# Rescheduling the rotary half-swap of the differential keys on the vector engine, from the end of the dk projection into the query up-projection turns

A Trainium2 kernel in raw Bass, reviewed for correctness before it was run.

## The reference

~~~python
import math
import jax, jax.numpy as jnp
from jax import lax
import numpy as np
D_MODEL = 1024
BATCH = 1
SEQ = 256
DEPTH = 2
N_META = 16
Q_BLOCK = 128
ROPE_THETA = 500000.0
RMS_EPS = 1e-6
MLA_HEADS = 8
MLA_NOPE = 64
MLA_ROPE = 32
MLA_V = 64
MLA_Q_RANK = 384
MLA_KV_RANK = 256
DIFF_HEADS = 4
DIFF_DH = 64
DIFF_ROPE = DIFF_DH // 4
D_FF = -(-(8 * D_MODEL) // (3 * 256)) * 256
COL_Q_LAT = MLA_Q_RANK
COL_KV_LAT = MLA_KV_RANK
COL_K_ROPE = MLA_ROPE
COL_DIFF_Q = DIFF_HEADS * 2 * DIFF_DH
COL_DIFF_K = DIFF_HEADS * 2 * DIFF_DH
COL_DIFF_V = DIFF_HEADS * 2 * DIFF_DH
COL_GATE_A = D_MODEL
COL_GATE_B = D_MODEL
IN_COLS = COL_Q_LAT + COL_KV_LAT + COL_K_ROPE + COL_DIFF_Q + COL_DIFF_K + COL_DIFF_V + COL_GATE_A + COL_GATE_B
SPLIT_POINTS = (
    COL_Q_LAT,
    COL_Q_LAT + COL_KV_LAT,
    COL_Q_LAT + COL_KV_LAT + COL_K_ROPE,
    COL_Q_LAT + COL_KV_LAT + COL_K_ROPE + COL_DIFF_Q,
    COL_Q_LAT + COL_KV_LAT + COL_K_ROPE + COL_DIFF_Q + COL_DIFF_K,
    COL_Q_LAT + COL_KV_LAT + COL_K_ROPE + COL_DIFF_Q + COL_DIFF_K + COL_DIFF_V,
    COL_Q_LAT + COL_KV_LAT + COL_K_ROPE + COL_DIFF_Q + COL_DIFF_K + COL_DIFF_V + COL_GATE_A,
)
kernel_name = "hybrid_mla_diffattn_gated_block"
def rms_norm(x, gain):
    xf = x.astype(jnp.float32)
    y = xf * lax.rsqrt(jnp.mean(xf * xf, axis=-1, keepdims=True) + RMS_EPS)
    return y.astype(x.dtype) * gain.astype(x.dtype)
def rope_tables(length, rot_dim, dtype):
    inv = ROPE_THETA ** (-jnp.arange(0, rot_dim, 2, dtype=jnp.float32) / rot_dim)
    ang = jnp.arange(length, dtype=jnp.float32)[:, None] * inv[None, :]
    return jnp.cos(ang).astype(dtype), jnp.sin(ang).astype(dtype)
def apply_rope(t, cos, sin):
    half = cos.shape[-1]
    c = cos[None, :, None, :]
    s = sin[None, :, None, :]
    t1, t2, rest = t[..., :half], t[..., half:2 * half], t[..., 2 * half:]
    return jnp.concatenate([t1 * c - t2 * s, t2 * c + t1 * s, rest], axis=-1)
def to_query_blocks(t):
    b, l, h, d = t.shape
    return t.reshape(b, l // Q_BLOCK, Q_BLOCK, h, d).transpose(1, 0, 3, 2, 4)
def from_query_blocks(t):
    nb, b, h, qb, d = t.shape
    return t.transpose(1, 0, 3, 2, 4).reshape(b, nb * qb, h * d)
def causal_probs(qb, k, start, scale):
    s = jnp.einsum('bhqd,bhkd->bhqk', qb, k).astype(jnp.float32) * scale
    qpos = start + jnp.arange(qb.shape[2])
    kpos = jnp.arange(k.shape[2])
    mask = kpos[None, :] <= qpos[:, None]
    s = jnp.where(mask[None, None], s, -jnp.inf)
    return jax.nn.softmax(s, axis=-1)
def causal_attention(q, k, v, scale):
    kt = k.transpose(0, 2, 1, 3)
    vt = v.transpose(0, 2, 1, 3)
    qblocks = to_query_blocks(q)
    starts = jnp.arange(qblocks.shape[0]) * Q_BLOCK
    def one_block(args):
        qb, start = args
        p = causal_probs(qb, kt, start, scale)
        return jnp.einsum('bhqk,bhkd->bhqd', p.astype(vt.dtype), vt)
    return from_query_blocks(lax.map(one_block, (qblocks, starts)))
def causal_diff_attention(q1, k1, q2, k2, v, lam, scale):
    k1t = k1.transpose(0, 2, 1, 3)
    k2t = k2.transpose(0, 2, 1, 3)
    vt = v.transpose(0, 2, 1, 3)
    q1b = to_query_blocks(q1)
    q2b = to_query_blocks(q2)
    starts = jnp.arange(q1b.shape[0]) * Q_BLOCK
    def one_block(args):
        qa, qc, start = args
        p = causal_probs(qa, k1t, start, scale) - lam * causal_probs(qc, k2t, start, scale)
        return jnp.einsum('bhqk,bhkd->bhqd', p.astype(vt.dtype), vt)
    out = lax.map(one_block, (q1b, q2b, starts))
    nb, b, h, qb, d = out.shape
    return out.transpose(1, 0, 3, 2, 4).reshape(b, nb * qb, h, d)
def setup_inputs(seed: int = 0) -> dict:
    key = jax.random.key(seed)
    ks = jax.random.split(key, 20)
    f32 = jnp.float32
    def w(k, shape, fan_in):
        return jax.random.normal(k, shape, f32) * (fan_in ** -0.5)
    def gain(k, shape):
        return 1.0 + 0.02 * jax.random.normal(k, shape, f32)
    return {
        "x": jax.random.normal(ks[0], (BATCH, SEQ, D_MODEL), f32),
        "meta_tokens": jax.random.normal(ks[1], (N_META, D_MODEL), f32),
        "norm_mix_pre": gain(ks[2], (DEPTH, D_MODEL)),
        "norm_mix_post": gain(ks[3], (DEPTH, D_MODEL)),
        "norm_ffn_pre": gain(ks[4], (DEPTH, D_MODEL)),
        "norm_ffn_post": gain(ks[5], (DEPTH, D_MODEL)),
        "w_in": w(ks[6], (DEPTH, D_MODEL, IN_COLS), D_MODEL),
        "mla_q_norm": gain(ks[7], (DEPTH, MLA_Q_RANK)),
        "mla_kv_norm": gain(ks[8], (DEPTH, MLA_KV_RANK)),
        "mla_w_uq": w(ks[9], (DEPTH, MLA_Q_RANK, MLA_HEADS * (MLA_NOPE + MLA_ROPE)), MLA_Q_RANK),
        "mla_w_ukv": w(ks[10], (DEPTH, MLA_KV_RANK, MLA_HEADS * (MLA_NOPE + MLA_V)), MLA_KV_RANK),
        "w_o_mla": w(ks[11], (DEPTH, MLA_HEADS * MLA_V, D_MODEL), MLA_HEADS * MLA_V),
        "diff_lambda": 0.1 * jax.random.normal(ks[12], (DEPTH, 4, DIFF_DH), f32),
        "diff_subln": gain(ks[13], (DEPTH, 2 * DIFF_DH)),
        "w_o_diff": w(ks[14], (DEPTH, DIFF_HEADS * 2 * DIFF_DH, D_MODEL), DIFF_HEADS * 2 * DIFF_DH),
        "w_out": w(ks[15], (DEPTH, D_MODEL, D_MODEL), D_MODEL),
        "w_gate_up": w(ks[16], (DEPTH, D_MODEL, 2 * D_FF), D_MODEL),
        "w_down": w(ks[17], (DEPTH, D_FF, D_MODEL), D_FF),
    }
def reference(x, meta_tokens, norm_mix_pre, norm_mix_post, norm_ffn_pre, norm_ffn_post,
              w_in, mla_q_norm, mla_kv_norm, mla_w_uq, mla_w_ukv, w_o_mla,
              diff_lambda, diff_subln, w_o_diff, w_out, w_gate_up, w_down):
    dt = x.dtype
    b, s, d = x.shape
    length = s + N_META
    l_pad = -(-length // Q_BLOCK) * Q_BLOCK
    meta = jnp.broadcast_to(meta_tokens.astype(dt)[None], (b, N_META, d))
    r = jnp.concatenate([meta, x, jnp.zeros((b, l_pad - length, d), dt)], axis=1)
    cos_mla, sin_mla = rope_tables(l_pad, MLA_ROPE, dt)
    cos_dif, sin_dif = rope_tables(l_pad, DIFF_ROPE, dt)
    mla_scale = 1.0 / math.sqrt(MLA_NOPE + MLA_ROPE)
    diff_scale = 1.0 / math.sqrt(DIFF_DH)
    for layer in range(DEPTH):
        h = rms_norm(r, norm_mix_pre[layer])
        proj = h @ w_in[layer].astype(dt)
        (q_lat, kv_lat, k_pe, dq, dk, dv, g_a, g_b) = jnp.split(proj, SPLIT_POINTS, axis=-1)
        c_q = rms_norm(q_lat, mla_q_norm[layer])
        qa = (c_q @ mla_w_uq[layer].astype(dt)).reshape(b, l_pad, MLA_HEADS, MLA_NOPE + MLA_ROPE)
        qa = jnp.concatenate([qa[..., :MLA_NOPE], apply_rope(qa[..., MLA_NOPE:], cos_mla, sin_mla)], axis=-1)
        c_kv = rms_norm(kv_lat, mla_kv_norm[layer])
        kva = (c_kv @ mla_w_ukv[layer].astype(dt)).reshape(b, l_pad, MLA_HEADS, MLA_NOPE + MLA_V)
        k_nope, va = kva[..., :MLA_NOPE], kva[..., MLA_NOPE:]
        k_rope = apply_rope(k_pe[:, :, None, :], cos_mla, sin_mla)
        ka = jnp.concatenate(
            [k_nope, jnp.broadcast_to(k_rope, (b, l_pad, MLA_HEADS, MLA_ROPE))], axis=-1)
        out_a = causal_attention(qa, ka, va, mla_scale) @ w_o_mla[layer].astype(dt)
        qd = apply_rope(dq.reshape(b, l_pad, DIFF_HEADS * 2, DIFF_DH), cos_dif, sin_dif)
        kd = apply_rope(dk.reshape(b, l_pad, DIFF_HEADS * 2, DIFF_DH), cos_dif, sin_dif)
        qd = qd.reshape(b, l_pad, DIFF_HEADS, 2, DIFF_DH)
        kd = kd.reshape(b, l_pad, DIFF_HEADS, 2, DIFF_DH)
        vd = dv.reshape(b, l_pad, DIFF_HEADS, 2 * DIFF_DH)
        lam_init = 0.8 - 0.6 * math.exp(-0.3 * layer)
        lp = diff_lambda[layer].astype(jnp.float32)
        lam = (jnp.exp(jnp.sum(lp[0] * lp[1])) - jnp.exp(jnp.sum(lp[2] * lp[3])) + lam_init)
        od = causal_diff_attention(qd[..., 0, :], kd[..., 0, :], qd[..., 1, :], kd[..., 1, :],
                                   vd, lam, diff_scale)
        od = rms_norm(od, diff_subln[layer]) * (1.0 - lam_init)
        out_b = od.reshape(b, l_pad, DIFF_HEADS * 2 * DIFF_DH) @ w_o_diff[layer].astype(dt)
        mix = (jax.nn.sigmoid(g_a) * out_a + jax.nn.sigmoid(g_b) * out_b) @ w_out[layer].astype(dt)
        r = r + rms_norm(mix, norm_mix_post[layer])
        h = rms_norm(r, norm_ffn_pre[layer])
        gu = h @ w_gate_up[layer].astype(dt)
        ff = (jax.nn.silu(gu[..., :D_FF]) * gu[..., D_FF:]) @ w_down[layer].astype(dt)
        r = r + rms_norm(ff, norm_ffn_post[layer])
    return r[:, N_META:N_META + s, :]
_drawn_inputs = setup_inputs
def setup_inputs(seed=0):
    import zlib
    import numpy as np
    out = dict(_drawn_inputs(seed))
    spreads = {}
    factors = {'norm_ffn_post': 3.379,
     'mla_q_norm': 8.0,
     'mla_kv_norm': 7.302,
     'diff_lambda': 8.0,
     'diff_subln': 7.788}
    for name, (base, spread) in spreads.items():
        noise = np.random.default_rng([zlib.crc32(name.encode()), seed]).standard_normal(out[name].shape)
        drawn = base * np.exp(spread * noise) if base else spread * noise
        out[name] = __import__('jax').numpy.asarray(drawn.astype(out[name].dtype))
    for name, factor in factors.items():
        out[name] = (out[name] * factor).astype(out[name].dtype)
    return out
~~~

## The kernel before

This version passed the check below.

Parts that the change does not touch are left out, as marked.

~~~python
import concourse.bass as bass
from concourse import mybir
from contextlib import ExitStack
import math
import numpy as np
P = 128
D_MODEL, SEQ, DEPTH, N_META = 1024, 256, 2, 16
TOK = SEQ + N_META
MLA_HEADS, NOPE, ROPE, MLA_V = 8, 64, 32, 64
Q_RANK, KV_RANK = 384, 256
DIFF_HEADS, DIFF_DH = 4, 64
DIFF_ROPE = DIFF_DH // 4
D_FF = -(-(8 * D_MODEL) // (3 * 256)) * 256
THETA, EPS = 500000.0, 1e-6
MLA_SCALE = 1.0 / math.sqrt(NOPE + ROPE)
DIFF_SCALE = 1.0 / math.sqrt(DIFF_DH)
LAM_INIT = [0.8 - 0.6 * math.exp(-0.3 * l) for l in range(DEPTH)]
MASKED = -1e30
KC = D_MODEL // P
QC, KVC = Q_RANK // P, KV_RANK // P
FC = D_FF // P
HW = NOPE + ROPE
DOWN_SPLIT = (6, 6, 5, 5)
SLOT = 8 * P
RING, RAW, AHEAD, BANKS = 8, 4, 6, 4
HI_AHEAD = AHEAD + 1
CH = [(0, 16), (16, 144), (144, 272)]
KEYS = [(0, 128), (128, 256), (256, 272)]
B0, B1, A0, A1 = 0, 272, 272, 416
HEAD_SUMS = 448
UNITS = DIFF_HEADS + MLA_HEADS
MAPS = 2 * DIFF_HEADS + MLA_HEADS
# ... lines 33 to 36 left out
NORMS = 7
PRE_MIX, NQ, NKV, NDIFF, POST_MIX, PRE_FFN, POST_FFN = range(NORMS)
PE_ADDS = {PRE_MIX, POST_MIX, PRE_FFN, POST_FFN}
LAST_NORM = NORMS * DEPTH - 1
CHUNKS = {PRE_MIX: KC, NQ: QC, NKV: KVC, POST_MIX: KC, PRE_FFN: KC, POST_FFN: KC}
ENDS = {"lat": [1] * 6, "dq": [1] * 4, "dk": [1] * 4, "dv": [1] * 4, "uq": [2, 2, 2], "ukv": [4, 4],
        "gate": [1] * 16, "oa": [2] * 4, "ob": [2] * 4, "out": [1] * 8, "gu": [1] * (2 * FC),
        "down": [0, 0, 0, 1] * KC}
TURNS = [("uq", 0), ("dv", 0), ("uq", 1), ("dv", 1), ("uq", 2), ("dv", 2), ("ukv", 0), ("dv", 3), ("ukv", 1)]
O_DQ = Q_RANK + KV_RANK + ROPE
O_DK = O_DQ + DIFF_HEADS * 2 * DIFF_DH
O_DV = O_DK + DIFF_HEADS * 2 * DIFF_DH
O_G = O_DV + DIFF_HEADS * 2 * DIFF_DH
G_MIXPRE, G_MIXPOST, G_FFNPRE, G_FFNPOST, G_Q, G_KV, G_SUB = 0, 8, 16, 24, 32, 35, 37
GAINS = 38
C_ID, C_MASK, C_MASKM, C_COSD, C_SIND, C_COSM, C_SINM = 0, 128, 256, 512, 784, 1056, 1328
C_ALL = 1600
class Plan:
    def __init__(self):
# ... lines 56 to 58 left out
        for l in range(DEPTH):
            order = [(n, i) for n in ("lat", "dq", "dk") for i in range(len(ENDS[n]))] + TURNS
            order += [(n, i) for n in ("gate", "oa", "ob", "out", "gu", "down") for i in range(len(ENDS[n]))]
            for name, i in order:
# ... lines 63 to 75 left out
        for l in range(DEPTH):
            for k in range(NORMS):
                if k in CHUNKS:
                    K = l * NORMS + k
# ... lines 80 to 87 left out
def build_trunk(nc: bass.Bass, xT, weights, gains, lam_in, consts, outT):
    f32, f32r, bf16 = mybir.dt.float32, mybir.dt.float32r, mybir.dt.bfloat16
    ALU, ACT, AX = mybir.AluOpType, mybir.ActivationFunctionType, mybir.AxisListType
    plan = Plan()
    ctx = ExitStack()
    with ctx:
# ... lines 94 to 132 left out
        (maskmb,), _ = place(gates_last_at, [("maskmb", [16, 256], bf16)])
        rot = {"dq": b_t, "dk": gates[:, 8:12, :], "uq": gates[:, 6:8, :]}
        q_rot = gates[:, 4:6, :]
        krope = dv_t[:, 0, :]
# ... lines 137 to 159 left out
        ps = [ctx.enter_context(nc.psum_tensor(f"bank{i}", [P, 512], f32)) for i in range(8)]
        def sem(name):
            return ctx.enter_context(nc.semaphore(name))
# ... lines 163 to 167 left out
        hi_ready, lo_ready = sem("hi_ready"), sem("lo_ready")
        pe_done, tile_free = sem("pe_done"), sem("tile_free")
        dve_step = sem("dve_step")
        warm_ready, const_ready, lam_ready, lam_exp = sem("warm_ready"), sem("const_ready"), sem("lam_ready"), sem("lam_exp")
# ... lines 172 to 174 left out
        lat_ready_hi, lat_ready_lo = sem("lat_hi_ready"), sem("lat_lo_ready")
        rope_in, rope_done, kr_ready, k_copied, q_placed = (sem(n) for n in ("rope_in", "rope_done", "kr_ready", "k_copied", "q_placed"))
        v_ready, v_copied = sem("v_ready"), sem("v_copied")
        meta_half, meta_scores, meta_shift, meta_exp, meta_probs, meta_pt, meta_copied = (sem(n) for n in ("meta_half", "meta_scores", "meta_shift", "meta_exp", "meta_probs", "meta_pt", "meta_copied"))
# ... lines 179 to 231 left out
        def _(act):
# ... lines 233 to 291 left out
            for l in range(DEPTH):
                t0, K0 = T0(l), NORMS * l
                S = lambda name, i=0: plan.slot[l, name, i]
                TL = lambda name, i=0: plan.tile[l, name, i]
# ... lines 296 to 298 left out
                for i in range(6):
                    split(S("lat") + i + HI_AHEAD)
                    if i == 5:
                        continue
                    c0 = t0 if i < QC else 0
                    act.wait_ge(tile_free, TL("lat") + i + 1)
                    if l and i == 0:
                        act.wait_ge(pt_ready, UNITS * l)
                    act.activation(lat_hi[:, i, c0:], lat[:, i % 2, c0:], ACT.Copy,
                                   scale=gain[:, l, G_Q + i:G_Q + i + 1]).then_inc(lat_ready_hi, 1)
                    if i < QC:
                        square(K0 + NQ, i, lat[:, i % 2, c0:], c0)
                    else:
                        square(K0 + NKV, i - QC, lat[:, i % 2, c0:], c0)
                if l == 0:
                    act.wait_ge(lam_ready, 1)
                    act.activation(lam_e, lamp, ACT.Exp).then_inc(lam_exp, 1)
                for i in range(4):
                    split(S("dq") + i + HI_AHEAD)
                root(K0 + NQ, 7, Q_RANK, t0)
                root(K0 + NKV, 6, KV_RANK, 0)
                act.wait_ge(rope_done, 4 * l + 1)
                act.activation(k_t[64:96, :, :], krope[64:96, None, :].to_broadcast([32, MLA_HEADS, TOK]), ACT.Copy).then_inc(kr_ready, 1)
                for n in range(S("dq") + 4, S("dk") + 4):
                    split(n + HI_AHEAD)
                for st, i in TURNS:
# ... lines 325 to 329 left out
                    if st == "ukv":
                        for h in range(4 * i, 4 * i + 4):
                            act.wait_ge(tile_free, TL("ukv", h) + 1)
                            act.activation(k_t[0:64, h, :], kv_t[0:64, h, :], ACT.Copy).then_inc(k_copied, 1)
                def v_evac(g):
# ... lines 335 to 388 left out
                for q in range(4):
                    act.wait_ge(tile_free, TL("gate") + 4 * q + 4)
                    act.activation(gates[:, 4 * q:4 * q + 4, t0:], gates[:, 4 * q:4 * q + 4, t0:], ACT.Sigmoid).then_inc(sig_ready, 1)
                    if q % 2:
# ... lines 393 to 398 left out
                def square_tile(K, t, m):
                    if m == KC - 2:
                        act.activation(idle_act, eps, ACT.Sqrt)
                    if m < KC - 1 and K != LAST_NORM:
                        act.wait_ge(tile_free, t + 1)
                        square(K, m, y[:, m, t0:], t0)
                    else:
# ... lines 406 to 420 left out
                def pair(j, i=None, first=False):
# ... lines 422 to 425 left out
                    J = FC * l + j
                    split(s + HI_AHEAD, i, per)
                    if not first:
                        hi_ff(j - 1, i)
                    act.wait_ge(tile_free, t + 1 + o)
                    if J >= 2:
                        act.wait_ge(ff_prod, J - 1 + p)
# ... lines 433 to 446 left out
                TD, SD = TL("down"), S("down")
# ... lines 448 to 455 left out
        def _(pool):
# ... lines 457 to 462 left out
            def rope_add(l, i, dst, src):
                if i == 0:
                    pool.wait_ge(sq_added, plan.add0[NORMS * l + NKV] + KVC - 1)
                else:
                    pool.wait_ge(rope_done, 4 * l + i)
                pool.wait_ge(rope_in, 4 * l + i + 1)
                pool.tensor_tensor(dst, dst, src, ALU.add).then_inc(rope_done, 1)
            sum_squares(0, 0)
            for l in range(DEPTH):
# ... lines 472 to 474 left out
                rope_add(l, 0, krope[64:96, :], b_t[64:96, 0, :])
                rope_add(l, 1, dqk[:, 0:4, t0:], rot["dq"][:, :, t0:])
                rope_add(l, 2, dqk[:, 4:8, :], rot["dk"])
                rope_add(l, 3, q_rot[:, :, t0:], rot["uq"][:, :, t0:])
                pool.wait_ge(rope_done, 4 * (l + 1))
                for m in range(KC):
                    pool.wait_ge(tile_free, plan.tile[l, "ob", m] + 1)
                    pool.tensor_tensor(gates[:, 8 + m, t0:], gates[:, 8 + m, t0:], gates[:, m, t0:], ALU.add).then_inc(mix_ready, 1)
                sum_squares(K0 + POST_MIX, t0)
                sum_squares(K0 + PRE_FFN, t0)
                def product(j, i=None):
                    o = 0 if i is None else RING * i
                    p = 0 if i is None else 4 * i
                    J = FC * l + j
                    pool.wait_ge(silu_done, J + 1 + p)
                    pool.wait_ge(tile_free, plan.tile[l, "gu", 0] + 2 * j + 2 + o)
                    if J >= 2:
                        pool.wait_ge(ff_lo_ready, J - 1 + p)
# ... lines 493 to 502 left out
        def _(dve):
            steps = [0]
            def step(ins):
                steps[0] += 1
                ins.then_inc(dve_step, 1)
                return steps[0]
            def after(v):
                dve.wait_ge(dve_step, v)
            def split(n, i=None, per=0):
                if n >= plan.slots:
                    return
                u = 0 if i is None else per * i
                dve.wait_ge(hi_ready, n + 1 + u)
                dve.tensor_tensor(w_lo[:, n % RING, :], w_raw[:, n % RAW, :], w_hi[:, n % RING, :].bitcast(f32),
                                  ALU.subtract).then_inc(lo_ready, 1)
            def recip(K, t0, heads=1):
                n = heads * len(token_chunks(t0))
                dve.wait_ge(norm_std, K + 1)
                if K >= 2:
                    dve.wait_ge(norm_bc, K - 1)
                dve.reciprocal(rec[K % 2][:, 0:n], std[K % 2][:, 0:n]).then_inc(norm_rec, 1)
            def take(K, bank, dst, t0):
                dve.wait_ge(norm_bc, K + 1)
                dve.tensor_copy(dst[:, t0:], ps[bank][:, 64 + t0:64 + TOK]).then_inc(norm_ready, 1)
            def evac(t, dst, factor, rows=slice(0, P), t0=0):
                dve.wait_ge(pe_done, plan.tile_done[t])
                dve.tensor_tensor(dst, ps[t % BANKS][rows, t0:TOK], factor, ALU.mult).then_inc(tile_free, 1)
            def lo_part(b, c, g, l, t0):
                dve.wait_ge(h_hi, KC * b + c + 1)
                dve.scalar_tensor_tensor(out=hl[:, c, t0:], in0=r[:, c, t0:], scalar=gain[:, l, g + c:g + c + 1],
                                         in1=hh[:, c, t0:].bitcast(f32), op0=ALU.mult, op1=ALU.subtract).then_inc(h_lo, 1)
            def residual(b, K, gp, lp, t0):
                for c in range(KC):
                    if c:
                        dve.wait_ge(r_ready, KC * (b - 1) + c)
                    ins = dve.scalar_tensor_tensor(out=tres[:, t0:], in0=y[:, c, t0:], scalar=gain[:, lp, gp + c:gp + c + 1],
                                                   in1=ps[7][:, 64 + t0:64 + TOK], op0=ALU.mult, op1=ALU.mult)
                    if c < KC - 1:
                        after(step(ins))
                    else:
                        ins.then_inc(norm_ready, 1)
                        dve.wait_ge(norm_ready, K + 1)
                    dve.tensor_tensor(r[:, c, t0:], r[:, c, t0:], tres[:, t0:], ALU.add).then_inc(r_ready, 1)
                    if c:
                        lo_part(b, c - 1, *nxt(b), t0)
                lo_part(b, KC - 1, *nxt(b), t0)
            def nxt(b):
                return (G_FFNPRE, b // 2) if b % 2 else (G_MIXPRE, b // 2)
            dve.memset(eps, EPS).then_inc(const_ready, 1)
            dve.memset(ones, 1.0)
            dve.memset(identb[:, :], 0.0).then_inc(warm_ready, 1)
            dve.wait_ge(gain_in, 16)
            def quarter_split(q):
                dve.wait_ge(hi_ready if q == 3 else quarter_hi, 2 if q == 3 else q + 1)
                cols = slice(q * SLOT // 4, (q + 1) * SLOT // 4)
                dve.tensor_tensor(w_lo[:, 0:2, cols], w_raw[:, 0:2, cols], w_hi[:, 0:2, cols].bitcast(f32),
                                  ALU.subtract).then_inc(lo_ready if q == 3 else quarter_lo, 2 if q == 3 else 1)
            for c in range(KC):
                lo_part(0, c, G_MIXPRE, 0, 0)
                if c in (1, 5):
                    quarter_split(c // 2)
                    quarter_split(c // 2 + 1)
            split(2)
            split(3)
            split(4)
            split(5)
            recip(PRE_MIX, 0)
            take(PRE_MIX, 7, rstd_h, 0)
            def lambda_sums():
                dve.wait_ge(id_in, 16)
                dve.wait_ge(mask_in, 32)
                dve.tensor_copy(identb[:, :], ident)
                dve.tensor_copy(maskb[:, :], stage[:, 0, 0:P])
                dve.tensor_copy(maskmb[:, 0:128], stage[0:16, 0, 128:256])
                dve.tensor_copy(maskmb[:, 128:256], stage[0:16, 1, 0:128]).then_inc(const_ready, 1)
                pairs = lam_raw.rearrange("p (a two d) -> p a two d", a=2 * DEPTH, two=2)
                prod = tres[:, 0:256].rearrange("p (a d) -> p a d", a=2 * DEPTH)
                after(step(dve.tensor_tensor(prod, pairs[:, :, 0, :], pairs[:, :, 1, :], ALU.mult)))
                dve.reduce_sum(lamp, prod, AX.X).then_inc(lam_ready, 1)
            def lambdas():
                dve.wait_ge(lam_exp, 1)
                for l in range(DEPTH):
                    v = step(dve.tensor_tensor(neglam[:, l:l + 1], lam_e[:, 2 * l + 1:2 * l + 2], lam_e[:, 2 * l:2 * l + 1], ALU.subtract))
                    after(v)
                    step(dve.tensor_scalar(neglam[:, l:l + 1], neglam[:, l:l + 1], LAM_INIT[l], None, ALU.subtract))
                    step(dve.tensor_scalar(gsub[:, l:l + 1], gain[:, l, G_SUB:G_SUB + 1], 1.0 - LAM_INIT[l], None, ALU.mult))
                after(steps[0])
                dve.memset(idle, 0.0).then_inc(const_ready, 1)
            for l in range(DEPTH):
                t0, K0 = T0(l), NORMS * l
                S = lambda name, i=0: plan.slot[l, name, i]
                TL = lambda name, i=0: plan.tile[l, name, i]
                if l:
                    split(S("lat") + AHEAD)
                    recip(K0 + PRE_MIX, 0)
                    take(K0 + PRE_MIX, 7, rstd_h, 0)
                dve.wait_ge(norm_ready, K0 + PRE_MIX + 1)
                def rotary_factors():
                    for dst, tab in ((rc_d, cos_d), (rs_d, sin_d)):
                        step(dve.tensor_tensor(dst[:, :], rstd_h[:, :], tab, ALU.mult))
                    for dst, tab in ((rc_q, cos_m), (rs_q, sin_m)):
                        v = step(dve.tensor_tensor(dst[64:96, :], rstd_h[64:96, :], tab[64:96, :], ALU.mult))
                    after(v)
                for i in range(5):
                    c0 = t0 if i < QC else 0
                    if i >= 2 or l:
                        K = K0 + NQ if i < QC else K0 + NKV
                        prev = plan.sq0[K0 + NQ] + i - 1 if i >= 2 else plan.sq0[K0 - NORMS + NKV] + 2
                        dve.wait_ge(sq_ready, prev)
                    evac(TL("lat") + i, lat[:, i % 2, c0:], rstd_h[:, c0:], t0=c0)
                    if i or not l:
                        split(S("lat") + i + AHEAD)
                    dve.wait_ge(lat_ready_hi, 5 * l + i + 1)
                    dve.scalar_tensor_tensor(out=lat_lo[:, i, c0:], in0=lat[:, i % 2, c0:], scalar=gain[:, l, G_Q + i:G_Q + i + 1],
                                             in1=lat_hi[:, i, c0:].bitcast(f32), op0=ALU.mult, op1=ALU.subtract).then_inc(lat_ready_lo, 1)
                    if i == 3 and l == 0:
                        lambda_sums()
                if l == 0:
                    dve.wait_ge(tables_in, 16)
                rotary_factors()
                split(S("lat") + 5 + AHEAD)
                t = TL("lat") + 5
                swap_m = [(i + 16) % 32 for i in range(32)]
                swap_d = [(i + 8) % 16 if i < 16 else i for i in range(32)]
                dve.wait_ge(pe_done, plan.tile_done[t])
                v = step(dve.tensor_tensor(b_t[64:96, 0, :], ps[t % BANKS][64:96, 0:TOK], rs_q[64:96, :], ALU.mult))
                evac(t, krope[64:96, :], rc_q[64:96, :], rows=slice(64, 96))
                after(v)
                dve.wait_ge(tile_free, t + 1)
                dve.stream_shuffle(b_t[64:96, 0, :], b_t[64:96, 0, :], swap_m).then_inc(rope_in, 1)
                if l == 0:
                    lambdas()
                for st, base_c in (("dq", 0), ("dk", 4)):
                    c0 = t0 if st == "dq" else 0
                    b = rot[st]
                    if st == "dq":
                        dve.wait_ge(rope_done, 4 * l + 1)
                    for i in range(4):
                        split(S(st) + i + AHEAD)
                        t = TL(st) + i
                        dve.wait_ge(pe_done, plan.tile_done[t])
                        v = step(dve.tensor_tensor(b[:, i, c0:], ps[t % BANKS][:, c0:TOK], rs_d[:, c0:], ALU.mult))
                        evac(t, dqk[:, base_c + i, c0:], rc_d[:, c0:], t0=c0)
                        if st == "dq" and i == 3:
                            recip(K0 + NQ, t0)
                            recip(K0 + NKV, 0)
                        if st == "dk" and i == 1:
                            take(K0 + NQ, 7, rstd_q, t0)
                            take(K0 + NKV, 6, rstd_kv, 0)
                            dve.wait_ge(norm_ready, K0 + NKV + 1)
                            v = step(dve.tensor_tensor(rc_q[:, t0:], rstd_q[:, t0:], cos_m[:, t0:], ALU.mult))
                            v = step(dve.tensor_tensor(rs_q[:, t0:], rstd_q[:, t0:], sin_m[:, t0:], ALU.mult))
                    after(v)
                    dve.wait_ge(tile_free, TL(st) + 4)
                    dve.stream_shuffle(b[:, :, c0:], b[:, :, c0:], swap_d).then_inc(rope_in, 1)
                dve.wait_ge(kr_ready, l + 1)
                for st, i in TURNS:
                    if st != "ukv":
                        split(S(st, i) + AHEAD)
                    if st == "dv":
                        evac(TL("dv", i), dv_t[:, i, :], rstd_h[:, :])
                        if i == 0:
                            after(products)
                            dve.wait_ge(tile_free, TL("uq", 1) + 1)
                            dve.stream_shuffle(rot["uq"][:, :, t0:], rot["uq"][:, :, t0:], swap_m).then_inc(rope_in, 1)
                    elif st == "ukv":
                        for h in range(4 * i, 4 * i + 4):
                            evac(TL("ukv", h), kv_t[:, h, :], rstd_kv[:, :])
                            if h == 4 * i:
                                split(S(st, i) + AHEAD)
                    else:
                        for j in (2 * i, 2 * i + 1):
                            t = TL("uq", j)
                            dve.wait_ge(pe_done, plan.tile_done[t])
                            if j < 2:
                                products = step(dve.tensor_tensor(rot["uq"][:, j, t0:], ps[t % BANKS][:, t0:TOK], rs_q[:, t0:], ALU.mult))
                                evac(t, q_rot[:, j, t0:], rc_q[:, t0:], t0=t0)
                            else:
                                h = 2 * j - 4
                                dve.tensor_tensor(q_t[0:NOPE, h, t0:], ps[t % BANKS][0:NOPE, t0:TOK], rstd_q[0:NOPE, t0:], ALU.mult)
                                evac(t, q_t[0:NOPE, h + 1, t0:], rstd_q[NOPE:, t0:], rows=slice(NOPE, P), t0=t0)
                def gate(i):
                    evac(TL("gate") + i, gates[:, i, t0:], rstd_h[:, t0:], t0=t0)
                def unit_maps(u):
                    return [(4, 0, 0), (5, 1, 2)] if u < DIFF_HEADS else [(4 + u % 2, u % 2, 0)]
                def negmax(u):
                    U = UNITS * l + u
                    if U >= 2:
                        dve.wait_ge(probs_ready, U - 1)
                    scale = DIFF_SCALE if u < DIFF_HEADS else MLA_SCALE
                    for m, (bank, e, s) in enumerate(unit_maps(u)):
                        dve.wait_ge(scores_ready, MAPS * l + first_map(u) + m + 1)
                        dve.reduce_max(mx[u % 2][:, s:s + 1], ps[bank][:, B0:B1], AX.X)
                        v = step(dve.reduce_max(mx[u % 2][:, s + 1:s + 2], ps[bank][:, A0:A1], AX.X))
                        after(v)
                        dve.tensor_scalar(mx[u % 2][:, s:s + 2], mx[u % 2][:, s:s + 2], -scale, None, ALU.mult).then_inc(negmax_ready, 1)
                def probs(u):
                    M = MAPS * l + first_map(u)
                    s = sm[u % 2]
                    e = unit_maps(u)[0][1]
                    dve.wait_ge(exp_ready, M + 1)
                    v = step(dve.reciprocal(s[:, 0:2], s[:, 0:2]))
                    after(v)
                    step(dve.tensor_scalar(e_t[:, e, B0:B1], e_t[:, e, B0:B1], s[:, 0:1], None, ALU.mult))
                    ins = dve.tensor_scalar(e_t[:, e, A0:A1], e_t[:, e, A0:A1], s[:, 1:2], None, ALU.mult)
                    if u >= DIFF_HEADS:
                        ins.then_inc(probs_ready, 1)
                        return
                    step(ins)
                    dve.wait_ge(exp_ready, M + 2)
                    v = step(dve.reciprocal(s[:, 2:4], s[:, 2:4]))
                    after(v)
                    v = step(dve.tensor_scalar(s[:, 2:4], s[:, 2:4], neglam[:, l:l + 1], None, ALU.mult))
                    after(v)
                    for part, (a, b) in enumerate(((B0, B1), (A0, A1))):
                        ins = dve.scalar_tensor_tensor(out=e_t[:, 0, a:b], in0=e_t[:, 1, a:b], scalar=s[:, 2 + part:3 + part],
                                                       in1=e_t[:, 0, a:b], op0=ALU.mult, op1=ALU.add)
                    ins.then_inc(probs_ready, 1)
                def out_part(u):
                    if u < DIFF_HEADS:
                        dve.wait_ge(pv_ready, UNITS * l + u + 1)
                        dve.tensor_copy(od[:, u, t0:], ps[7][:, t0:TOK]).then_inc(out_copied, 1)
                    else:
                        h = u - DIFF_HEADS
                        o = 64 * (h % 2)
                        dve.wait_ge(out_hi, MLA_HEADS * l + h + 1)
                        dve.tensor_tensor(am_lo[o:o + 64, h // 2, t0:], ps[7][o:o + 64, t0:TOK], am_hi[o:o + 64, h // 2, t0:].bitcast(f32),
                                          ALU.subtract).then_inc(out_copied, 1)
                for i in range(16):
                    u = i - 4
                    if u < 0:
                        split(S("gate") + i + AHEAD)
                        if i == 3 and l == 0:
                            m3 = lambda a: a.rearrange("p (a b) -> p a b", a=16)
                            dve.wait_ge(meta_scores, 1)
                            v = step(dve.reduce_max(mxm, m3(ps[7][0:16, 0:256]), AX.X))
                            after(v)
                            dve.tensor_tensor(m3(pm[:, 0, :]), m3(ps[7][0:16, 0:256]), mxm[:, :, None].to_broadcast([16, 16, 16]),
                                              ALU.subtract).then_inc(meta_shift, 1)
                            dve.wait_ge(meta_exp, 1)
                            v = step(dve.reduce_sum(mxm, m3(pm[:, 1, :]), AX.X))
                            after(v)
                            v = step(dve.reciprocal(mxm, mxm))
                            after(v)
                            v = step(dve.tensor_scalar(mxm[:, 12:16], mxm[:, 12:16], neglam[0:16, 0:1], None, ALU.mult))
                            after(v)
                            v = step(dve.tensor_tensor(m3(pm[:, 2, :]), m3(pm[:, 1, :]), mxm[:, :, None].to_broadcast([16, 16, 16]), ALU.mult))
                            after(v)
                            dve.tensor_tensor(pm[:, 2, 128:192], pm[:, 2, 128:192], pm[:, 2, 192:256], ALU.add).then_inc(meta_probs, 1)
                        if i == 3:
                            negmax(0)
                        gate(i)
                        continue
                    if u:
                        negmax(u)
                    probs(u)
                    if u >= 1:
                        out_part(u - 1)
                    split(S("gate") + i + AHEAD)
                    gate(i)
                out_part(UNITS - 1)
                K = K0 + NDIFF
                recip(K, t0, DIFF_HEADS)
                for m in range(KC):
                    if m % 4 == 0:
                        dve.wait_ge(sig_ready, 4 * l + m // 4 + 1)
                    evac(TL("oa") + m, gates[:, m, t0:], gates[:, m, t0:], t0=t0)
                    if m == 2:
                        dve.wait_ge(norm_bc, K + 1)
                        for d in range(DIFF_HEADS):
                            dve.tensor_tensor(od[:, d, t0:], ps[4 + d][:, 64 + t0:64 + TOK], od[:, d, t0:], ALU.mult).then_inc(od_ready, 1)
                    if m in (4, 5):
                        for d in (2 * m - 8, 2 * m - 7):
                            dve.wait_ge(od_hi_ready, DIFF_HEADS * l + d + 1)
                            dve.scalar_tensor_tensor(out=od_lo[:, d, t0:], in0=od[:, d, t0:], scalar=gsub[:, l:l + 1],
                                                     in1=od_hi[:, d, t0:].bitcast(f32), op0=ALU.mult, op1=ALU.subtract).then_inc(od_lo_ready, 1)
                    if m % 2:
                        split(S("oa") + m // 2 + AHEAD)
                dve.memset(idle, 0.0).then_inc(norm_ready, 1)
                def mix_low(m):
                    dve.wait_ge(mix_hi, KC * l + m + 1)
                    dve.tensor_tensor(hl[:, m, t0:], gates[:, 8 + m, t0:], hh[:, m, t0:].bitcast(f32), ALU.subtract).then_inc(mix_lo, 1)
                for m in range(KC):
                    if m % 4 == 0:
                        dve.wait_ge(sig_ready, 4 * l + m // 4 + 3)
                    if m % 2 == 0:
                        split(S("ob") + m // 2 + AHEAD)
                    evac(TL("ob") + m, gates[:, 8 + m, t0:], gates[:, 8 + m, t0:], t0=t0)
                    if m >= 2:
                        mix_low(m - 2)
                mix_low(KC - 2)
                mix_low(KC - 1)
                def to_y(K, t, m):
                    if m < KC - 1 and K != LAST_NORM:
                        dve.wait_ge(pe_done, plan.tile_done[t])
                    else:
                        dve.wait_ge(sq_ready, plan.sq0[K] + m + 1)
                    if K == LAST_NORM:
                        dve.tensor_scalar(y[:, m, t0:], ps[t % BANKS][:, t0:TOK], gain[:, l, G_FFNPOST + m:G_FFNPOST + m + 1], None,
                                          ALU.mult).then_inc(tile_free, 1)
                    else:
                        dve.tensor_copy(y[:, m, t0:], ps[t % BANKS][:, t0:TOK]).then_inc(tile_free, 1)
                for m in range(KC):
                    split(S("out") + m + AHEAD)
                    to_y(K0 + POST_MIX, TL("out") + m, m)
                recip(K0 + POST_MIX, t0)
                dve.wait_ge(norm_bc, K0 + POST_MIX + 1)
                residual(2 * l + 1, K0 + POST_MIX, G_MIXPOST, l, t0)
# ... lines 811 to 814 left out
                def pair(j, i=None, first=False):
# ... lines 816 to 818 left out
                    J = FC * l + j
                    if not first:
                        split(s + AHEAD, i, RING)
                    for k, buf in ((0, gbuf), (1, ubuf)):
                        dve.wait_ge(pe_done, plan.tile_done[t + k] + o)
                        if J >= 2:
                            dve.wait_ge(ff_prod if k else silu_done, J - 1 + p)
                        dve.tensor_tensor(buf[:, j % 2, t0:], ps[(t + k) % BANKS][:, t0:TOK], rstd_h[:, t0:], ALU.mult).then_inc(tile_free, 1)
                        if k == 0:
                            split(s + 1 + AHEAD, i, RING)
# ... lines 829 to 851 left out
            for c in range(0, KC, 2):
                after(step(dve.tensor_tensor(y[:, c:c + 2, N_META:], y[:, c:c + 2, N_META:], rstd2, ALU.mult)))
                dve.tensor_tensor(r[:, c:c + 2, N_META:], r[:, c:c + 2, N_META:], y[:, c:c + 2, N_META:], ALU.add).then_inc(r_ready, 1)
        @block.tensor
        def _(pe):
            def slot_ready(n, i=None):
                pe.wait_ge(lo_ready, n + 1 + (0 if i is None else RING * i))
            def bank_free(t, i=None, per=0):
                if t >= BANKS:
                    pe.wait_ge(tile_free, t - BANKS + 1 + (0 if i is None else per * i))
            def block(t, n, at, width, hi, lo, t0, first, last):
                dst = ps[t % BANKS][0:width, t0:TOK]
# ... lines 864 to 932 left out
            for l in range(DEPTH):
                t0, K0 = T0(l), NORMS * l
                S = lambda name, i=0: plan.slot[l, name, i]
                TL = lambda name, i=0: plan.tile[l, name, i]
# ... lines 937 to 955 left out
                def latent_spreads():
                    norm_spread(K0 + NQ, 7, t0)
                    norm_spread(K0 + NKV, 6, 0)
                for st, src, c0 in (("dq", late, t0), ("dk", full, 0)):
                    for i in range(4):
                        slot_ready(S(st) + i)
                        tile(TL(st) + i, S(st) + i, 0, P, src, c0, inside={6: latent_spreads} if (st, i) == ("dk", 1) else None)
                        if st == "dq" and i == 3:
                            norm_sums(K0 + NQ, 7, t0)
                            norm_sums(K0 + NKV, 6, 0)
# ... lines 966 to 979 left out
                def v_transposes(g):
                    if g == 0:
                        pe.wait_ge(norm_ready, K0 + NKV + 1)
                        pe.wait_ge(tile_free, TL("dv", 3) + 1)
                    else:
                        pe.wait_ge(tile_free, TL("ukv", 4 * g - 1) + 1)
                        pe.wait_ge(v_copied, 9 * l + 3 * g)
                    for c, (a, b) in enumerate(KEYS):
# ... lines 988 to 1020 left out
                def scores(u):
                    U = UNITS * l + u
# ... lines 1023 to 1045 left out
                def pv(u):
                    U = UNITS * l + u
# ... lines 1048 to 1086 left out
                K = K0 + NDIFF
# ... lines 1088 to 1144 left out
                else:
                    norm_sums(K0 + POST_FFN, 7, t0)
                    norm_spread(K0 + POST_FFN, 7, t0)
def rope_table(rot, rows, period):
    half = rot // 2
    inv = (np.float32(THETA) ** (-np.arange(0, rot, 2, dtype=np.float32) / np.float32(rot))).astype(np.float32)
    ang = (np.arange(TOK, dtype=np.float32)[:, None] * inv[None, :]).astype(np.float32)
    c, s = np.cos(ang).T.astype(np.float32), np.sin(ang).T.astype(np.float32)
    cos, sin = np.ones((P, TOK), np.float32), np.zeros((P, TOK), np.float32)
    for p0 in range(rows, P, period):
        cos[p0:p0 + half], cos[p0 + half:p0 + rot] = c, c
        sin[p0:p0 + half], sin[p0 + half:p0 + rot] = s, -s
    return cos, sin
def constants():
# ... lines 1159 to 1167 left out
def pack_weights(w_in, w_uq, w_ukv, w_oa, w_ob, w_out, w_gu, w_down):
    plan = Plan()
    packed = np.zeros((plan.slots, P, SLOT), np.float32)
    def blocks(w, k0, k1, c0, width):
        a = w[k0 * P:k1 * P, c0:c0 + width]
        return a.reshape(k1 - k0, P, width).transpose(1, 0, 2).reshape(P, (k1 - k0) * width)
    def put(n, parts):
# ... lines 1175 to 1178 left out
    for l in range(DEPTH):
        S = lambda name, i=0: plan.slot[l, name, i]
        for i in range(5):
            put(S("lat") + i, [blocks(w_in[l], 0, KC, i * P, P)])
        put(S("lat") + 5, [blocks(w_in[l], 0, KC, Q_RANK + KV_RANK - NOPE, HW)])
        for st, o in (("dq", O_DQ), ("dk", O_DK), ("dv", O_DV)):
            for i in range(4):
                put(S(st, i), [blocks(w_in[l], 0, KC, o + i * P, P)])
# ... lines 1187 to 1209 left out
def kernel(x, meta_tokens, norm_mix_pre, norm_mix_post, norm_ffn_pre, norm_ffn_post, w_in, mla_q_norm,
# ... lines 1211 to 1213 left out
    A = lambda a: np.asarray(a)
# ... lines 1215 to 1225 left out
    ins = [nc.dram_tensor(k, v.shape, f32, kind="ExternalInput").ap() for k, v in arrays.items()]
    out = nc.dram_tensor("out_t", (P, KC * SEQ), f32, kind="ExternalOutput").ap()
# ... lines 1228 to 1232 left out
~~~

## The change

The rotary swap of the differential keys is a full-width `stream_shuffle` that sat between the last dk tile and the first turn of uq, dv and ukv tiles. The change wraps the shuffle and its two waits in a helper, `swap_diff`. It keeps the dq call where it was and issues the dk call after the first two uq tiles have been evacuated. The vector engine can then free the uq PSUM banks sooner, and the GpSimd rotary add for dk still runs before the one for uq.

~~~diff
--- before.py
+++ after.py
@@ -631,8 +631,12 @@
                 dve.wait_ge(tile_free, t + 1)
                 dve.stream_shuffle(b_t[64:96, 0, :], b_t[64:96, 0, :], swap_m).then_inc(rope_in, 1)
                 if l == 0:
                     lambdas()
+                def swap_diff(st, products, c0):
+                    after(products)
+                    dve.wait_ge(tile_free, TL(st) + 4)
+                    dve.stream_shuffle(rot[st][:, :, c0:], rot[st][:, :, c0:], swap_d).then_inc(rope_in, 1)
                 for st, base_c in (("dq", 0), ("dk", 4)):
                     c0 = t0 if st == "dq" else 0
                     b = rot[st]
                     if st == "dq":
@@ -651,11 +655,10 @@
                             take(K0 + NKV, 6, rstd_kv, 0)
                             dve.wait_ge(norm_ready, K0 + NKV + 1)
                             v = step(dve.tensor_tensor(rc_q[:, t0:], rstd_q[:, t0:], cos_m[:, t0:], ALU.mult))
                             v = step(dve.tensor_tensor(rs_q[:, t0:], rstd_q[:, t0:], sin_m[:, t0:], ALU.mult))
-                    after(v)
-                    dve.wait_ge(tile_free, TL(st) + 4)
-                    dve.stream_shuffle(b[:, :, c0:], b[:, :, c0:], swap_d).then_inc(rope_in, 1)
+                    if st == "dq":
+                        swap_diff(st, v, c0)
                 dve.wait_ge(kr_ready, l + 1)
                 for st, i in TURNS:
                     if st != "ukv":
                         split(S(st, i) + AHEAD)
@@ -676,8 +679,10 @@
                             dve.wait_ge(pe_done, plan.tile_done[t])
                             if j < 2:
                                 products = step(dve.tensor_tensor(rot["uq"][:, j, t0:], ps[t % BANKS][:, t0:TOK], rs_q[:, t0:], ALU.mult))
                                 evac(t, q_rot[:, j, t0:], rc_q[:, t0:], t0=t0)
+                                if j:
+                                    swap_diff("dk", v, 0)
                             else:
                                 h = 2 * j - 4
                                 dve.tensor_tensor(q_t[0:NOPE, h, t0:], ps[t % BANKS][0:NOPE, t0:TOK], rstd_q[0:NOPE, t0:], ALU.mult)
                                 evac(t, q_t[0:NOPE, h + 1, t0:], rstd_q[NOPE:, t0:], rows=slice(NOPE, P), t0=t0)
~~~

## The check

The check is the build for the chip, then a run in the instruction-level simulator with its race detector on. The run must end, and the outputs must be finite and agree with the reference within bounds. The ways it can end:

A. it passes
B. a data race: two accesses to the same memory (SBUF, PSUM or DRAM) that nothing orders, a PSUM bank conflict among them
C. a semaphore race: a wait that different increments can meet, or an increment or clear that is not ordered with a wait and can change what the wait sees
D. deadlock or hang: instructions wait on each other for ever, whether the build finds the cycle, the simulator stops, or the run times out
E. NaN or inf turns up in an output or on the way
F. wrong values: finite, but they differ from the reference by more than the check allows
G. a read of memory that was never written or still holds another tile's data, or an access out of bounds
H. the build refuses the kernel: no space, an operand or instruction that the hardware rules do not allow, or a check of the builder such as low-precision accumulation
I. the chip stops the program with an error

## The review, before the run

**Order of `rope_in`.** Each layer still increments in the order krope, dq, dk, uq. The dk shuffle now follows uq tile 1, and the uq shuffle follows in turn `("dv", 0)`. Pool waits for `4 * l + i + 1`, so `rope_add(l, 2)` still gets the dk increment. Four increments meet four waits per layer. Safe.

**The dk shuffle itself.** `v` still names the dk i=3 product, because the TURNS loop assigns only `products`. `after(v)` covers `rot["dk"]`, and `wait_ge(tile_free, TL("dk") + 4)` covers the `dqk[:, 4:8]` evacuations. Later increments on both semaphores come from the same in-order engine. Safe.

**Buffers.** The dk products sit in `gates[:, 8:12]`. The two uq tiles write gates 6:8 and 4:6, so nothing overlaps. Gates 8 to 11 are rewritten only by `gate(8)` onward, long after `negmax(0)` has waited for scores. Safe.

**Deadlock.** The shuffle now depends on uq tiles 0 and 1 and on `kr_ready`. The latter needs `rope_done >= 4l+1`. In the visible code nothing waits for the dk rotary add before those uq tiles. A hidden PE or ACT wait there is possible but unlikely.

**What else the old `after(v)` ordered.** This place deserves the least trust. At dk i=1 DVE writes `rc_q[:, t0:]` and `rs_q[:, t0:]` with two `step` calls. No wait of their own follows. `v` is then overwritten at i=2 and i=3. The old `after(v)` closed the dk loop with the i=3 count, and it therefore also waited for these two earlier steps. The first readers are in turn `("uq", 0)`: the product with `rs_q[:, t0:]` and `evac(t, q_rot[:, j, t0:], rc_q[:, t0:], t0=t0)`. After the change, `after(v)` comes behind both tiles j=0 and j=1, so all four reads precede it.

Every DVE wait left between the write and the first read, checked for whether it covers the write by another route:

- `pe_done` for dk 2 and dk 3. Their banks need only the evacuations of dq 2 and dq 3.
- `kr_ready`. ACT raises it after the krope add, which is older.
- `hi_ready` in the splits. The last is slot S(dk)+10. Its raw buffer (RAW = 4) needs the subtract of S(dk)+6, issued at dk i=0. Its ring slot (RING = 8) needs S(dk)+2 consumed. Covering the write would take the subtract of S(dk)+8, issued at dk i=2.
- `pe_done` for uq 0 and uq 1. With BANKS = 4 they need `tile_free` past dk 0 and dk 1. The dk 1 evacuation is issued before the two table writes.
- `norm_ready >= K0+NKV+1`. It precedes the writes and covers only the two `take` copies.

None of them covers the writes, so the reads are ordered by DVE issue order alone. The Trainium skill's VectorE page (on the DRAIN) says the pipeline flush does not make a same-engine read-after-write safe and that a semaphore does. It also says one intervening DVE instruction removes the stale read in practice. Several instructions intervene here, so the values are probably right.

A detector that works from semaphores still sees an unordered pair. The rest of the kernel guards dependent DVE pairs: `rotary_factors` ends in `after(v)`, `residual` waits on `tres`, and `probs` waits before each scalar use.

**Numerics, shapes, build.** `rot[st][:, :, c0:]` is the same access pattern as before, with `c0 = 0` for dk. No new instruction form, dtype or allocation appears.

Chances: A 0.17, B 0.74, C 0.02, D 0.03, E 0.005, F 0.02, G 0.005, H 0.005, I 0.005.

Forecast: B.

## The result

The version failed with a data race.

~~~text
RaceCondition: Single-core race (core 0)
READ(rsin_q_63) without proper synchronization with prior op WRITE(rsin_q_63) which is DVE instruction #82, but this READ is only synchronized with DVE instructions through #80.
Prior Instruction I-2468 : DVE TensorTensor out=[dt.float32@rsin_q_63_set:[[272, 128], [1, 272]]] in=[dt.float32@rstd_q_57_set:[[272, 128], [1, 272]], dt.float32@cst_64_set+944:[[1216, 128], [1, 272]]] op=AluOpType.mult  update:S[dve_step]++1
Current Instruction I-2485 : DVE TensorTensor wait:S[pe_done]>=15 out=[dt.float32@gates_74_set+1632:[[4352, 128], [1, 272]]] in=[dt.float32@bank2_set:[[512, 128], [1, 272]], dt.float32@rsin_q_63_set:[[272, 128], [1, 272]]] op=AluOpType.mult  update:S[dve_step]++1
~~~

## The repair

A later version passed the same check. Against the failing version:

~~~diff
--- before.py
+++ after.py
@@ -652,18 +652,19 @@
                             recip(K0 + NKV, 0)
                         if st == "dk" and i == 1:
                             take(K0 + NQ, 7, rstd_q, t0)
                             take(K0 + NKV, 6, rstd_kv, 0)
                             dve.wait_ge(norm_ready, K0 + NKV + 1)
                             v = step(dve.tensor_tensor(rc_q[:, t0:], rstd_q[:, t0:], cos_m[:, t0:], ALU.mult))
                             v = step(dve.tensor_tensor(rs_q[:, t0:], rstd_q[:, t0:], sin_m[:, t0:], ALU.mult))
                     if st == "dq":
                         swap_diff(st, v, c0)
+                after(v)
                 dve.wait_ge(kr_ready, l + 1)
                 for st, i in TURNS:
                     if st != "ukv":
                         split(S(st, i) + AHEAD)
                     if st == "dv":
                         evac(TL("dv", i), dv_t[:, i, :], rstd_h[:, :])
                         if i == 0:
                             after(products)
                             dve.wait_ge(tile_free, TL("uq", 1) + 1)
~~~

## Why

**The fault.** At dk i=1 the vector engine rewrites its two rotary tables:

`v = step(dve.tensor_tensor(rc_q[:, t0:], rstd_q[:, t0:], cos_m[:, t0:], ALU.mult))`
`v = step(dve.tensor_tensor(rs_q[:, t0:], rstd_q[:, t0:], sin_m[:, t0:], ALU.mult))`

No wait follows either one, and `v` is overwritten by the products at i=2 and i=3. Before the change, `after(v)` closed the dk loop. It was written for the shuffle's input, but `dve_step` is one running count, so waiting for the i=3 product also waited for both table writes. The change moved that wait, with the shuffle, to behind the second uq tile. The first uq product, which reads `rs_q`, now comes before it.

**Matching the message.** The output `gates_74_set+1632` is 6 rows of 272, which is `gates[:, 6, :]`, tile 0 of `rot["uq"]`. With 6 lat, 4 dq and 4 dk tiles ahead of it, uq 0 is tile 14. That gives bank 14 % 4 = 2 and fits the printed `pe_done` wait of 15. The prior operation reads the constants at 944, the last 272 columns of a row of 1216. `C_SINM` is likewise the last 272 columns of `C_ALL`, which fits `sin_m`, and the other input is `rstd_q`. It is the `rs_q` write.

Counting DVE compute instructions from the start of the vector engine's program, the part before the layer loop included:

- Through the krope shuffle: 50.
- After `lambdas()`: 57.
- After the dq tiles, two `recip` calls and the dq shuffle: 72.
- After dk i=0 and i=1: 78.
- The two `take` copies: #79 and #80. The `rc_q` write is #81 and the `rs_q` write is #82.

So "only synchronized with DVE instructions through #80" is the wait `dve.wait_ge(norm_ready, K0 + NKV + 1)`, which covers the second `take`. It stands before the table writes and cannot cover them.

On `dve_step`, the `rs_q` write makes the count 20 and the dk i=3 product makes it 22. The last `dve_step` wait before the read is the one in the dq shuffle, for 16. The next, for 22, is inside `swap_diff("dk", v, 0)`, after uq tiles 0 and 1 have read both tables. The wait on tile 14 does not help: its bank needs only the evacuation of tile 10 (dk 0), #75.

**The repair.** It adds one line, `after(v)`, between the dk loop and `dve.wait_ge(kr_ready, l + 1)`. There `v` is still the dk i=3 product, so in layer 0 the wait is again for 22 and covers #81 and #82 before any uq read. This is a true semaphore order on the producing instructions, so it cures the fault and does not merely quiet the check. The same line stands inside the layer loop and serves layer 1 as well.

Nothing else changes. The helper and the late dk shuffle stay, and that version passed, so moving the shuffle was not itself the fault. The `after(products)` inside `swap_diff` is now redundant for dk but harmless.

**Not settled.** The message names only `rs_q`. The `rc_q` write, #81, was equally uncovered for the evacuation of uq 0, but no report shows it. No time was shown for any version, so whether the late shuffle gains anything is unknown.

## On a chip

Probably no harm on a chip: seven DVE instructions (#83 to #89) stand between the write and the first read, #90, and the Trainium skill's VectorE page says a same-engine read-after-write is unsafe without a semaphore but that one intervening DVE instruction removed the stale read. This rests on that page's measurement for other instruction pairs and on the count from the code; nothing was run on a chip.

## The review in hindsight

The review named the cause and the letter. The deciding step was to ask what else the old `after(v)` had ordered, beyond the shuffle it was moved with: it "therefore also waited for these two earlier steps". It then went through every DVE wait left between the write and the read, and found none that covers the write.

The `norm_ready` entry, "covers only the two `take` copies", is the very limit the tool printed: #80 is the second of those copies.

Its remark "Several instructions intervene here" fits the count of seven; its view of the chip was not tested. No real flaw shows in the parts that bear on the result.

## What to carry to other kernels

When a wait on a running count is moved or made conditional, list every earlier increment it covered, not only the operand named beside it, and find the first reader of each. In this run the race detector did not take issue order on the vector engine as synchronization between a write and a later read, and the Trainium skill's VectorE page likewise says that the pipeline flush does not make such a read safe. If a consumer is delayed, check that a wait covering each of those writes still stands in front of the remaining readers, and check buffer reuse and deadlock again for the moved consumer.
